# A change to a kernel

A Trainium2 kernel in raw Bass. Each change is traced through the code before it is run; then its result is given, and at the end why.

## The inputs

From the reference program:

~~~python
D_MODEL = 1024
BATCH = 1
SEQ = 512
DEPTH = 1
CHUNK = 64
CONV_CH = 512
CONV_WIDTH = 31
HG_HEADS = 4
HG_DK = 128
HG_DV = 128
HG_WIDTH = HG_HEADS * HG_DK
SB_HEADS = 8
SB_DH = 64
SB_WIDTH = SB_HEADS * SB_DH
N_BRANCH = 3
D_FF = 4 * D_MODEL
QBLK = 128
EPS = 1e-6
IN_SIZES = (CONV_CH, CONV_CH, HG_WIDTH, HG_WIDTH, HG_HEADS * HG_DV, HG_HEADS * HG_DV,
            SB_WIDTH, SB_WIDTH, SB_WIDTH, N_BRANCH * D_MODEL)
D_IN = int(sum(IN_SIZES))
SPLIT_IDX = [int(v) for v in np.cumsum(IN_SIZES)[:-1]]
_first_inputs = first_inputs
_narrow_inputs = first_inputs
DEPTH_2 = 2
N_HEADS = 8
HEAD_DIM = 128
D_ATTN = N_HEADS * HEAD_DIM
Q_BLOCK = 128
FORGET_BIAS = 2.0
D_RNN = D_MODEL
N_RNN_BLOCKS = 16
RNN_BLOCK = D_RNN // N_RNN_BLOCKS
CONV_WIDTH_2 = 4
LRU_C = 8.0
D_FF_2 = 2816
NORM_EPS = 1e-6
N_IN = 3 * D_ATTN + N_HEADS + 2 * D_RNN + 2 * D_MODEL
_drawn_inputs = setup_inputs
def setup_inputs(seed=0):
    out = dict(first_inputs(seed))
    for name, value in second_inputs(seed + 1).items():
        if name != "x":
            out[name + "_2"] = value
    return out
def setup_inputs(seed=0):
    import zlib
    import numpy as np
    out = dict(_drawn_inputs(seed))
    spreads = {}
    factors = {'gate_b': 4.997,
     'conv_ln_b': 3.172,
     'sb_qn_g': 4.384,
     'sb_kn_g': 3.059,
     'ffn1_norm_2': 4.953,
     'mix_norm_2': 4.656,
     'q_norm_2': 8.0,
     'k_norm_2': 8.0,
     'conv_b_2': 2.959,
     'lru_b_a_2': 8.0,
     'lru_b_x_2': 8.0,
     'ffn2_norm_2': 5.709}
    for name, (base, spread) in spreads.items():
        noise = np.random.default_rng([zlib.crc32(name.encode()), seed]).standard_normal(out[name].shape)
        drawn = base * np.exp(spread * noise) if base else spread * noise
        out[name] = __import__('jax').numpy.asarray(drawn.astype(out[name].dtype))
    for name, factor in factors.items():
        out[name] = (out[name] * factor).astype(out[name].dtype)
    return out
~~~

## The kernel

This version passes the check below. Parts that the changes do not touch are left out, as marked.

~~~python
from contextlib import ExitStack, contextmanager
import concourse.bass as bass
from concourse import mybir
F32 = mybir.dt.float32
F32R = mybir.dt.float32r
I8 = mybir.dt.int8
ALU = mybir.AluOpType
ACT = mybir.ActivationFunctionType
AX_X = mybir.AxisListType.X
P = 128
S = 512
D = 1024
KT = D // P
TT = S // P
RING = 3
# ... lines 16 to 18 left out
MOD_RING = 8
MOD_FIRST = 2 * KT
MOD_STEP = 4
CONV_CH = 512
CT = CONV_CH // P
TAPS = 31
PAD = TAPS - 1
HG_HEADS = 4
SB_HEADS = 8
SB_DH = 64
MLP_CHUNKS = 4 * D // (2 * P)
LAYERS = 2
# ... lines 31 to 33 left out
PLAIN = 3
# ... lines 35 to 37 left out
MLP_FAST, MLP_TILES = MLP_CHUNKS - MLP_PLAIN, 7
TOK = S // 2
# ... lines 40 to 43 left out
PAST = [sum(n * g for n, g in zip(TRIPS[:k], GROUP)) for k in range(PARTS + 1)]
LOWERED = [sum(n * g for n, g in zip(TRIPS[:k], LOWS)) for k in range(PARTS + 1)]
LRU_C = 8.0
EPS = 1e-6
# ... lines 48 to 54 stand in the diff
UNITS = sum(SEGMENTS)
LEAD = 2
assert len(SEGMENTS) == PARTS + 1
PAR1 = {}
for _name, _n in (("mod_b", MODS), ("norm1_g", KT), ("gate_b", 3 * KT), ("conv_w", TAPS * CT), ("conv_b", CT),
                  ("ln_g", CT), ("ln_b", CT), ("lb", HG_HEADS), ("hg_g", 1), ("sbq_g", 1), ("sbk_g", 1), ("norm2_g", KT)):
    PAR1[_name] = (sum(n for _, n in PAR1.values()), _n)
N_PAR1 = sum(n for _, n in PAR1.values())
PAR2 = {}
for _name, _n in (("ffn1_g", KT), ("mix_g", KT), ("ffn2_g", KT), ("b_q", KT), ("b_k", KT), ("b_v", KT), ("b_f", 1), ("b_xr", KT),
                  ("b_gr", KT), ("b_ga", KT), ("b_gn", KT), ("q_g", 1), ("k_g", 1), ("conv_w", TAPS_2 * KT), ("conv_b", KT),
                  ("b_a", KT), ("b_x", KT), ("lam", KT)):
    PAR2[_name] = (sum(n for _, n in PAR2.values()), _n)
# ... lines 68 to 73 left out
        self.shift = 0
    def at(self, more=0):
        value = self.n + more
        for register, per in self.turns:
            value = register * per + value
        return value
    def widen(self):
        self.ring, self.shift = WIDE, (2 - self.n) % WIDE
# ... lines 82 to 107 left out
        self.part = Count()
# ... lines 109 to 114 left out
        self.relu_sq = Count()
# ... lines 116 to 118 left out
        self.hid = Count()
# ... lines 120 to 124 left out
        self.par = Count()
# ... lines 126 to 130 left out
        self.rt = Count()
# ... lines 132 to 138 left out
        self.sq = Count()
        self.split = Count()
# ... lines 141 to 153 left out
                      self.rounded, "rt": self.rt, "sc": self.sc, "scaled": self.scaled, "scan": self.scan, "spl": self.spl, "singles": self.singles, "sq": self.sq, "split": self.split, "sums": self.sums, "squares": self.squares, "t": self.t, "tiles": self.tiles, "turn":
# ... lines 155 to 157 left out
    before = {k: v.n for k, v in counts.named.items()}
# ... lines 159 to 171 left out
def build(nc, x_t, c_row, par1, par2, lru, forget, mod_w, first, stream, cum_rows, out_t):
    with ExitStack() as ctx:
        def sb(name, shape, dt=F32):
            return ctx.enter_context(nc.sbuf_tensor(name, shape, dt))
        def sem(name):
            return ctx.enter_context(nc.semaphore(name))
        ps = ctx.enter_context(nc.psum_tensor("ps", [P, 8, S], F32))
        raw = sb("raw", [P, RING, D])
        w_hi = sb("w_hi", [P, RING, D], F32R)
        w_lo = sb("w_lo", [P, RING, D], F32R)
        a_hi, a_lo = sb("a_hi", [P, KT, S], F32R), sb("a_lo", [P, KT, S], F32R)
        b_hi, b_lo = sb("b_hi", [P, KT, S], F32R), sb("b_lo", [P, KT, S], F32R)
        xres = sb("xres", [P, KT, S])
        params = sb("params", [P, max(N_PAR1, N_PAR2)])
        cols = sb("cols", [P, 128])
# ... lines 187 to 191 left out
        before = sb("before", [P, P])
# ... lines 193 to 195 left out
        sgate = sb("sgate", [P, 2, S])
# ... lines 197 to 200 left out
        with ExitStack() as under:
# ... lines 202 to 204 left out
            q11_hi, t_hi = overlay("q11_hi", [P, 4, TOK]), overlay("t_hi", [P, 4, 4, TOK])
# ... lines 206 to 217 left out
        def par(table, name, i=0, n=1):
            at, size = table[name]
            assert i + n <= size
            return params[:, at + i:at + i + n]
        modp = cols[:, 8:56]
        scale1 = cols[:, 56:64]
        scale2 = cols[:, 64:72]
# ... lines 225 to 235 left out
        rt, tt, sq_sum = area(N0, S), area(N0 + S, 2, S), area(N0 + 3 * S, S)
# ... lines 237 to 295 left out
        def attn_gate(m):
            return area(qkv_at[0] + m * S, S) if m < QKV // S else sgate[:, m - QKV // S, :]
# ... lines 298 to 301 left out
        fast_own = [area(ARENA - BRANCH + i * D, D) for i in range(3)]
        gate_s23, up_s23, both_s4 = (area(ARENA - BRANCH + i * D, D) for i in range(3, 6))
        assert 6 * D <= BRANCH and 4 * S + 2 * 5 * 4 * TOK <= N0
        FS = 4 * S + 2 * 5 * 4 * TOK
# ... lines 306 to 311 stand in the diff
        x_part_loaded = [sem(f"x_part_loaded{i}") for i in range(4)]
        first_loaded = [sem(f"first_loaded{k}") for k in range(KT)]
        masks_ready, c_spread = sem("masks_ready"), sem("c_spread")
        even_squares, pair_squares, first_summed, first_rt, x_scaled, first_ready = (
            sem("even_squares"), sem("pair_squares"), sem("first_summed"), sem("first_rt"), sem("x_scaled"), sem("first_ready"))
        mod_loaded = [sem(f"mod_loaded{i}") for i in range(MOD_RING)]
        late_loaded = [sem(f"late_loaded{i}") for i in range(2)]
        raw_loaded = [sem(f"raw_loaded{i}") for i in range(RING)]
        mod_used, mod_ready, c_ready, consts_ready = sem("mod_used"), sem("mod_ready"), sem("c_ready"), sem("consts_ready")
        hi_ready, lo_ready = sem("hi_ready"), sem("lo_ready")
        tiles_done, act_evacuated, dve_evacuated, aux_evacuated = (
            sem("tiles_done"), sem("act_evacuated"), sem("dve_evacuated"), sem("aux_evacuated"))
        tile_scaled = sem("tile_scaled")
        sq_ready, x_sq_ready, x_sq_added = sem("sq_ready"), sem("x_sq_ready"), sem("x_sq_added")
        square_full, square_split = sem("square_full"), sem("square_split")
        stat_done, rt_ready, normalised = sem("stat_done"), sem("rt_ready"), sem("normalised")
        t_ready, op_rounded, op_ready, hidden_ready = sem("t_ready"), sem("op_rounded"), sem("op_ready"), sem("hidden_ready")
        conv_ready, mean_done, centred = sem("conv_ready"), sem("mean_done"), sem("centred")
        gelu_ready, lru_scanned = sem("gelu_ready"), sem("lru_scanned")
        keep_asked, keep_ready, log_asked, log_ready = sem("keep_asked"), sem("keep_ready"), sem("log_asked"), sem("log_ready")
        decay_asked, decay_ready, level_ready, level_done, level_merged, head_done = (
            sem("decay_asked"), sem("decay_ready"), sem("level_ready"), sem("level_done"), sem("level_merged"), sem("head_done"))
        z_done, z_read, log1p_ready, sp_ready, arg_done, diag_ready, a_ready, sigmoid_ready = (
            sem("z_done"), sem("z_read"), sem("log1p_ready"), sem("sp_ready"), sem("arg_done"), sem("diag_ready"), sem("a_ready"),
            sem("sigmoid_ready"))
        spl_logged, spl_ready = (
            sem("spl_logged"), sem("spl_ready"))
        f_asked, f_logged, cum_ready, cum_stored, cum_spread = (
            sem("f_asked"), sem("f_logged"), sem("cum_ready"), sem("cum_stored"), sem("cum_spread"))
        gates_done, lru_ready, root_asked, root_ready = sem("gates_done"), sem("lru_ready"), sem("root_asked"), sem("root_ready")
        halves_turned = sem("halves_turned")
        forget_loaded = sem("forget_loaded")
        fast_loaded = [sem(f"fast_loaded{j}") for j in range(6)]
# ... lines 345 to 350 stand in the diff
        first_copied = sem("first_copied")
        xn_ready, xn_rounded, turns_made, turns_rounded, turns_ready = (
            sem("xn_ready"), sem("xn_rounded"), sem("turns_made"), sem("turns_rounded"), sem("turns_ready"))
        scores_done, max_ready, exp_ready, probs_ready, turned, turned_copied = (
            sem("scores_done"), sem("max_ready"), sem("exp_ready"), sem("probs_ready"), sem("turned"), sem("turned_copied"))
# ... lines 356 to 361 left out
        def fast_units(part):
            if part == 0:
                w1, w2, d1, d2 = mlp_raw
                return [w1, w2, mlp_s23, mlp_s4, d1, d2]
            g1, g2, u1, u2, d1, d2 = fast_raw(part)
# ... lines 367 to 373 stand in the diff
        @block.sync
        def _(sp):
            def load_x(i):
                sp.dma_start(xres[:, 2 * i:2 * i + 2, :], x_t[:, 2 * i:2 * i + 2, :]).then_inc(x_part_loaded[i], 16)
# ... lines 378 to 448 left out
        def _(pool):
# ... lines 450 to 503 left out
            pool.memset(cols[:, 127:128], 0.0).then_inc(masks_ready, 1)
            def low(to, of, hi, pieces=4, half=None):
                for q in range(pieces):
                    at = slice(q * D // pieces, (q + 1) * D // pieces)
                    last = pool.tensor_tensor(to[:, at], of[:, at], hi[:, at].bitcast(F32), ALU.subtract)
                    if half is not None and 2 * q + 2 == pieces:
                        last.then_inc(half, 1)
                return last
            def low_run(first, end):
                n = first
                while n < end:
                    turns = (end - n) // RING
                    if n % RING == 0 and turns:
                        with pool.Fori(n // RING, n // RING + turns) as i:
                            for s in range(RING):
                                pool.wait_ge(hi_ready, i * RING + (s + 1))
                                low(w_lo[:, s, :], raw[:, s, :], w_hi[:, s, :]).then_inc(lo_ready, 1)
                        n += turns * RING
                    else:
                        s = n % RING
                        pool.wait_ge(hi_ready, n + 1)
                        low(w_lo[:, s, :], raw[:, s, :], w_hi[:, s, :]).then_inc(lo_ready, 1)
                        n += 1
            def low_turns(part, k):
                pool.wait_ge(turns_rounded, part * 4 + k + 1)
                flat = [v[:, k, :, :].rearrange("p a b -> p (a b)") for v in (t_lo, t_hi)]
                low(flat[0], x_turns[k], flat[1]).then_inc(turns_ready, 1)
# ... lines 531 to 537 stand in the diff
                with pool.Fori(0, TRIPS[part]) as i:
                    for j, of in enumerate(fast_units(part)):
                        s = (end + j) % RING
                        pool.wait_ge(fast_hi, i * LOWS[part] + (LOWERED[part] + j + 1))
                        if part == 0 and j == 3:
                            pool.tensor_tensor(w_lo[:, s, 0:S], of, w_hi[:, s, 0:S].bitcast(F32), ALU.subtract).then_inc(fast_lo, 1)
                        else:
                            low(w_lo[:, s, :], of, w_hi[:, s, :], 2, down_half if part == 0 and j == 4 else None).then_inc(fast_lo, 1)
            low_run(n, UNITS)
        @block.tensor
        def _(pe):
            c = Counts()
            def mm3(out, hi, lo, x_hi, x_lo, start, stop):
                pe.matmul(out, lo, x_hi, start=start, stop=False)
                pe.matmul(out, hi, x_lo, start=False, stop=False)
                return pe.matmul(out, hi, x_hi, start=False, stop=stop)
            def unit():
                pe.wait_ge(lo_ready, c.units.at(1))
                c.units.n += 1
                return (c.units.n - 1) % RING
# ... lines 558 to 561 left out
            def bank_v():
                need(pe, dve_evacuated, c.dve.at(1 - c.dve.ring))
                c.dve.n += 1
                return 2 + (c.dve.n - 1 + c.dve.shift) % c.dve.ring
            def tile(last):
                last.then_inc(tiles_done, 1)
                c.tiles.n += 1
# ... lines 569 to 641 left out
            def x_stats():
                need(pe, rt_ready, c.rt.at(0))
                need(pe, aux_evacuated, c.aux.at(0))
                need(pe, lru_scanned, c.scan.at(-1))
                pe.wait_ge(x_sq_added, c.sums.at(KT - 2))
                pe.matmul(ps[:, 7, :], ones_p, sq_sum, start=True, stop=False).then_inc(stat_done, 1)
                pe.wait_ge(x_sq_ready, c.squares.at(KT))
                pe.matmul(ps[:, 7, :], ones_p, tt[:, (KT - 1) % 2, :], start=False, stop=True).then_inc(stat_done, 1)
                c.sums.n += KT - 2
                c.squares.n += KT
                c.sq.n += 2
                c.rt.n += 1
            def split_stats():
                need(pe, rt_ready, c.rt.at(0))
                need(pe, aux_evacuated, c.aux.at(0))
                need(pe, lru_scanned, c.scan.at(-1))
                pe.wait_ge(square_split, c.split.at(1))
                minus_ones = neg_tri[:, 0:1].to_broadcast([P, P])
                pe.matmul(ps[:, 7, :], minus_ones, sq_lo, start=True, stop=False)
                pe.matmul(ps[:, 7, :], minus_ones, sq_hi, start=False, stop=True).then_inc(stat_done, 1)
                c.split.n += 1
                c.sq.n += 1
                c.rt.n += 1
# ... lines 665 to 812 left out
            def sb_pair(g, last_outs):
# ... lines 814 to 855 left out
                if g == 0:
                    pe.wait_ge(op_ready, c.op.at(0))
# ... lines 858 to 867 left out
            pe.wait_ge(normalised, c.rt.at(0))
# ... lines 869 to 871 left out
            c.dve.widen()
            for g in range(4):
                project_half(0, None, g == 0)
            c.op.n += 4
# ... lines 876 to 889 stand in the diff
                s = (c.units.n + j) % RING
                for k in range(4):
                    w = slice(half * 4 * P + k * P, half * 4 * P + k * P + P)
                    x_hi, x_lo = operand(k)
                    last = mm3(out, w_hi[:, s, w], w_lo[:, s, w], x_hi, x_lo, k == 0, k == 3)
                last.then_inc(fast_done, 1)
            def turn(n):
                return lambda k: (t_hi[:, k, n, :], t_lo[:, k, n, :])
# ... lines 898 to 904 left out
            def mlp_chunk(first):
                left, right = slice(0, TOK), slice(TOK, S)
                x, z, y, w = UP_BANKS
                if first:
                    pe.wait_ge(act_evacuated, c.act.at(0))
# ... lines 910 to 1025 left out
            def lru_gates(pair):
# ... lines 1027 to 1037 left out
                def quarter(t, rows, turned):
                    cols = rows if not turned else low if rows == high else high
# ... lines 1040 to 1147 left out
        def _(act):
            c = Counts()
            table = ["none"]
            def logs():
                if table[0] != "logs":
                    act.preload_act_table_set("natural_log_exp_and_others")
                    table[0] = "logs"
            def round_unit(slot, loaded):
                act.wait_ge(raw_loaded[slot], loaded)
                act.activation(w_hi[:, slot, :], raw[:, slot, :], ACT.Copy).then_inc(hi_ready, 1)
            def tick(ahead=0):
                need(act, tiles_done, c.tiles.at(ahead))
                round_unit((c.units.n + LEAD) % RING, c.units.quarter(LEAD))
                c.units.n += 1
            def evacuate(out, func, bias=0.0, scale=1.0):
                act.wait_ge(tiles_done, c.tiles.at(1))
                act.activation(out, ps[:, c.act.n % 2, :], func, bias=bias, scale=scale).then_inc(act_evacuated, 1)
# ... lines 1165 to 1168 left out
            def evacuate_scaled(out, func, bias=0.0):
                act.wait_ge(tile_scaled, c.scaled.at(1))
                act.activation(out, ps[:, c.act.n % 2, :], func, bias=bias).then_inc(act_evacuated, 1)
                if func != ACT.Identity:
                    table[0] = "evicted"
                c.scaled.n += 1
                c.tiles.n += 1
                c.act.n += 1
# ... lines 1177 to 1185 stand in the diff
                act.activation(spare_square(c.sq.n), tile, ACT.Square).then_inc(sq_ready, 1)
                c.sq.n += 1
            def full_square(tile):
                need(act, square_split, c.split.at(0))
                act.activation(sq_sum, tile, ACT.Square).then_inc(square_full, 1)
                c.split.n += 1
                c.sq.n += 1
            def inverse_rms(n, late=0, sign=1.0):
                logs()
                act.wait_ge(stat_done, c.sq.at(-late))
                need(act, normalised, c.rt.at(0))
                act.activation(rt, ps[:, 7, :], ACT.Ln, bias=eps_col, scale=sign / n)
                act.drain()
                act.activation(rt, rt, ACT.Exp, scale=-0.5).then_inc(rt_ready, 1)
                c.rt.n += 1
            def round_tiles(dst, ks, shift=None):
                need(act, tiles_done, c.tiles.at(0))
                for k in ks:
                    act.wait_ge(t_ready, c.t.at(1))
                    t = tt[:, c.t.n % 2, :]
                    if shift is None:
                        act.activation(dst[:, k, :], t, ACT.Copy).then_inc(op_rounded, 1)
                    else:
                        act.activation(dst[:, k, :], t, ACT.Identity, bias=shift[:, k:k + 1]).then_inc(op_rounded, 1)
                    c.t.n += 1
            def x_square(k):
                if k >= 2:
                    act.wait_ge(x_sq_added, c.sums.at(max(k - 2, 1)))
                act.activation(tt[:, k % 2, :], xres[:, k, :], ACT.Square).then_inc(x_sq_ready, 1)
                if k == KT - 1:
                    c.sums.n += KT - 2
# ... lines 1217 to 1419 left out
            for g in range(4):
# ... lines 1421 to 1431 left out
                if g == 3:
# ... lines 1433 to 1437 left out
                    act.activation(b_hi[:, 3, :], sb_out[:, 3, :], ACT.Copy).then_inc(op_rounded, 1)
                act.drain()
                act.activation(sgate[:, :, :], sgate[:, :, :], ACT.Sigmoid).then_inc(sigmoid_ready, 1)
# ... lines 1441 to 1444 left out
            def round_merged(merged, k, passed):
                act.wait_ge(dve_evacuated, c.dve.at(k + 1 - passed))
                act.activation(a_hi[:, k, :], merged[:, k, :], ACT.Copy).then_inc(op_rounded, 1)
            for g in range(4):
                tick()
                if g < 2:
                    half = (hg_q, hg_v)[g]
                    act.activation(half, half, ACT.Sigmoid).then_inc(sigmoid_ready, 1)
                    table[0] = "evicted"
                pass_v(2)
                if g:
                    round_merged(xres, 2 * g - 2, 2 * g + 2)
                    round_merged(xres, 2 * g - 1, 2 * g + 2)
            tick()
            for k in (KT - 2, KT - 1):
                round_merged(xres, k, KT)
            def project_v(n):
# ... lines 1462 to 1484 stand in the diff
                tick(ahead=1)
                tick(ahead=2)
                inverse_rms(D, sign=-1.0)
            def raw_after_project(g):
                logs()
                for m in range(KT):
# ... lines 1491 to 1500 stand in the diff
                logs()
# ... lines 1502 to 1514 stand in the diff
            def load_layer(layer):
                act.wait_ge(op_ready, c.op.at(0))
                act.dma_start(params[:, 0:N_PAR2], par2[layer]).then_inc(par_loaded, 16)
                act.dma_start(arena[:, 0:2 * KT * HALF], lru[layer]).then_inc(lru_loaded, 16)
                act.dma_start(forget_w[:, :, :], forget[layer]).then_inc(forget_loaded, 16)
            c.op.n += KT + 4 + HG_HEADS + 4 + KT
            act.wait_ge(op_ready, c.op.at(0))
            act.dma_start(xres[:, :, :], x_t).then_inc(x_loaded, 16)
            final_project()
            norm(b_hi, modp[:, 3 * KT:4 * KT])
            c.op.n += KT
            def down():
# ... lines 1527 to 1537 stand in the diff
                    act.drain()
                    relu_square(half, m)
                c.hid.n += 2
            def round_turns(k):
                act.wait_ge(turns_made, 4 * c.part.n + k + 1)
                act.activation(t_hi[:, k, :, :].rearrange("p a b -> p (a b)"), x_turns[k], ACT.Copy).then_inc(turns_rounded, 1)
            def mlp_round(j, chunk):
                raw_at = {0: 0, 1: 1, 4: 2, 5: 3}
                if j in raw_at:
                    act.wait_ge(mlp_loaded[raw_at[j]], c.mlp_raw.at(16 * chunk + 16))
                if j in (1, 2, 3):
                    act.wait_ge(mlp_summed, c.mlp_sums.at(4 * chunk + {1: 2, 2: 4, 3: 4}[j]))
                slot, n = (ENDS[0] + j) % RING, S if j == 3 else D
                act.activation(w_hi[:, slot, 0:n], fast_units(0)[j], ACT.Copy).then_inc(fast_hi, 1)
            def mlp_chunk(last):
# ... lines 1553 to 1566 left out
                act.wait_ge(hidden_ready, c.hid.at(0))
                for m in (1, 0):
                    act.wait_ge(mlp_ready, c.mlp_ready.at(2 - m))
                    act.activation(sgate[:, m, :], ps[:, UP_BANKS[2 * m], :], ACT.Relu).then_inc(mlp_relu, 1)
# ... lines 1571 to 1577 left out
                pass_v(4)
                act.wait_ge(tiles_done, c.tiles.at(0))
                next_unit(2)
                if not last:
                    for m in range(2):
                        relu_square(0, m)
                c.fast.n += MLP_TILES
                c.mlp_raw.n += 16
# ... lines 1586 to 1604 stand in the diff
            act.wait_ge(tiles_done, c.tiles.at(0))
            mlp_round(2, 0)
            with loop(act, MLP_FAST - 1, c, fast=MLP_TILES, mlp_raw=16, mlp_sums=4, mlp_ready=2, hid=2, tiles=8, dve=8):
                mlp_chunk(False)
# ... lines 1609 to 1611 left out
            raw_after_down("ffn1_g")
            c.conv.n += 1
            def gate_tiles(ticks, beside=lambda m: None):
# ... lines 1615 to 1620 left out
            def round_xn(k):
                act.wait_ge(xn_ready, 4 * (c.part.n - 1) + k + 1)
                act.activation(q11_hi[:, k, :], x_turns[k][:, 0:TOK], ACT.Copy)
                act.activation(a_hi[:, 4 + k, :], x_turns[k][:, S:2 * S], ACT.Copy).then_inc(xn_rounded, 1)
            def fast_round(j, chunk):
                raw_at = {0: 0, 1: 1, 3: 2, 4: 3, 7: 4, 8: 5}
                if j in raw_at:
                    act.wait_ge(fast_loaded[raw_at[j]], c.fast_raw.at(16 * chunk + 16))
                if j in (1, 2, 6):
                    act.wait_ge(gate_summed, c.gate_sums.at(4 * chunk + {1: 2, 2: 4, 6: 4}[j]))
# ... lines 1631 to 1762 left out
            def queries_keys_values(g, beside, ticked=False):
                for n in range(4):
# ... lines 1765 to 1767 left out
                    dst, name = ((q_h, "b_q"), (k_h, "b_k"))[n // 2]
                    dst = dst[g % 2][:, n % 2, :]
# ... lines 1770 to 1796 left out
            def recurrent_in(t, j, scaled=False):
                if t == 0:
                    need(act, conv_ready, c.conv.at(0))
                (evacuate_scaled if scaled else evacuate)(xr[:, t, TAPS_2 - 1:TAPS_2 - 1 + S], ACT.Identity,
                                                          bias=par(PAR2, "b_xr", 2 * j + t))
# ... lines 1802 to 1919 left out
        def _(dve):
            c = Counts()
            def v_tile():
                dve.wait_ge(tiles_done, c.tiles.at(1))
                c.tiles.n += 1
                c.dve.n += 1
                return ps[:, 2 + (c.dve.n - 1 + c.dve.shift) % c.dve.ring, :]
            def pass_a(n=1):
                c.tiles.n += n
                c.act.n += n
            def low_part(dst, src_hi, tile):
                dve.wait_ge(op_rounded, c.rounded.at(1))
# ... lines 1932 to 1939 left out
            def split_square():
# ... lines 1941 to 1943 left out
                dve.tensor_tensor(sq_lo, sq_sum, sq_hi.bitcast(F32), ALU.subtract).then_inc(square_split, 1)
                c.sq.n += 1
            def split_full_square():
                dve.wait_ge(square_full, c.split.at(1))
                c.split.n += 1
                split_square()
            def split_sum():
                dve.wait_ge(x_sq_ready, c.squares.at(KT))
# ... lines 1952 to 1961 stand in the diff
                bank = ps[:, c.act.n % 2, :]
                dve.tensor_tensor(bank, bank, rt, ALU.mult).then_inc(tile_scaled, 1)
                c.tiles.n += 1
                c.act.n += 1
            def take_rt():
                c.squares.n += KT
                dve.wait_ge(rt_ready, c.rt.at(1))
                c.rt.n += 1
            def norm(hi, lo, scale, shift=None, beside=None):
                def scaled(k):
                    ins = dve.scalar_tensor_tensor(tt[:, (c.t.n + k) % 2, :], xres[:, k, :], scale[:, k:k + 1], rt, ALU.mult, ALU.mult)
                    return ins.then_inc(t_ready, 1)
                scaled(0)
                dve.drain()
                for k in range(KT):
                    if beside:
                        beside(k)
                    if k + 1 < KT:
                        scaled(k + 1)
                    elif beside is None:
                        dve.memset(cols[:, 126:127], 0.0).then_inc(normalised, 1)
                    t = tt[:, (c.t.n + k) % 2, :]
                    if shift is None:
                        low_part(lo[:, k, :], hi[:, k, :], t).then_inc(op_ready, 1)
                    else:
                        dve.wait_ge(op_rounded, c.rounded.at(1))
                        c.rounded.n += 1
                        dve.scalar_tensor_tensor(lo[:, k, :], t, shift[:, k:k + 1], hi[:, k, :].bitcast(F32), ALU.add, ALU.subtract
                                                 ).then_inc(op_ready, 1)
                    dve.drain()
                c.t.n += KT
# ... lines 1993 to 2015 left out
            for n in range(MOD_FIRST):
                unit, u = mod_stage[:, n % MOD_RING, :], n // 2 if n % 2 else KT + n // 2
# ... lines 2018 to 2151 left out
            def end(head, following, beside):
# ... lines 2153 to 2208 left out
            def later_unit(u):
                unit = late_stage[u % 2]
# ... lines 2211 to 2245 left out
            for g in range(4):
                pass_a(4)
                sb_pair(g)
                if g == 3:
                    for k in range(TT):
                        low_part(b_lo[:, k, :], b_hi[:, k, :], sb_out[:, k, :]).then_inc(op_ready, 1)
                dve.wait_ge(sigmoid_ready, HG_HEADS + g + 1)
# ... lines 2253 to 2257 left out
            def gated_split(merged, gate, sigmoids=None):
                for m in range(KT):
# ... lines 2260 to 2262 left out
                    if m:
                        low_part(a_lo[:, m - 1, :], a_hi[:, m - 1, :], merged[:, m - 1, :]).then_inc(op_ready, 1)
                dve.drain()
                low_part(a_lo[:, KT - 1, :], a_hi[:, KT - 1, :], merged[:, KT - 1, :]).then_inc(op_ready, 1)
            gated_split(xres, sb_gate, HG_HEADS + 5)
            dve.wait_ge(x_loaded, 16)
            def add_tile(m, scale):
                y = v_tile()
                dve.scalar_tensor_tensor(xres[:, m, :], y, scale, xres[:, m, :], ALU.mult, ALU.add).then_inc(dve_evacuated, 1)
            def add_tiles(scales, squares=False, beside=lambda n: None):
                for n, (m, scale) in enumerate(scales):
                    if squares and m == KT - 1:
                        add_square(m - 1)
                    add_tile(m, scale)
# ... lines 2277 to 2300 stand in the diff
                dve.tensor_copy(a_hi[:, n, :], t)
                dve.drain()
                dve.tensor_tensor(a_lo[:, n, :], t, a_hi[:, n, :].bitcast(F32), ALU.subtract).then_inc(hidden_ready, 1)
            def mlp_up(half, passed=False):
# ... lines 2305 to 2313 stand in the diff
                    dve.wait_ge(relu_squared, c.relu_sq.at(1))
                    c.relu_sq.n += 1
                    n = 2 * half + m
                    dve.tensor_tensor(a_lo[:, n, :], t, a_hi[:, n, :].bitcast(F32), ALU.subtract).then_inc(hidden_ready, 1)
            def turn_step(k, n):
                x_1a, x_1b, x_2a, x_2b = (x_turns[k][:, i * TOK:i * TOK + TOK] for i in range(4))
                dve.drain()
                if n == 0:
                    dve.tensor_tensor(x_1a, x_1b, x_1a, ALU.subtract)
                if n == 1:
                    dve.tensor_tensor(x_1b, x_2b, x_1b, ALU.subtract)
                if n == 2:
                    dve.tensor_tensor(x_2b, x_2b, x_1a, ALU.subtract)
                if n == 3:
                    dve.tensor_tensor(x_2a, x_2a, x_2b, ALU.subtract).then_inc(turns_made, 1)
# ... lines 2329 to 2331 left out
            def whole_x(k, i):
                dve.tensor_tensor(x_turns[k][:, i * S:i * S + S], b_hi[:, 4 * i + k, :].bitcast(F32), b_lo[:, 4 * i + k, :].bitcast(F32), ALU.add)
            def mlp_turns(k):
                whole_x(k, 0)
                whole_x(k, 1)
                turn_sums(k)
# ... lines 2338 to 2372 left out
            def mlp_step(half, m, step):
# ... lines 2374 to 2378 left out
                if step == 1:
                    dve.wait_ge(relu_squared, c.relu_sq.at(m + 1))
                    dve.tensor_tensor(a_lo[:, n, :], t, a_hi[:, n, :].bitcast(F32), ALU.subtract).then_inc(hidden_ready, 1)
            def mlp_chunk(last):
# ... lines 2383 to 2385 left out
                def beside(n):
# ... lines 2387 to 2398 left out
                c.fast_lo.n += LOWS[0]
                c.relu.n += 2
                c.copied.n += 1
                c.relu_sq.n += 2
# ... lines 2403 to 2417 stand in the diff
                    dve.wait_ge(turns_ready, 3)
                if n < 4:
                    mlp_sum(n, 0)
            dve.drain()
            c.tiles.n += 2
            add_tiles(mlp_out, beside=first_sums)
            mlp_up(0, True)
            dve.drain()
            with loop(dve, MLP_FAST - 1, c, fast=MLP_TILES, mlp_raw=16, fast_lo=LOWS[0], relu=2, copied=1, relu_sq=2, tiles=8, dve=8):
                mlp_chunk(False)
            mlp_chunk(True)
# ... lines 2429 to 2435 stand in the diff
                scale_tile()
                beside(1)
                for m in range(2):
                    dve.drain()
                    y = v_tile()
                    dve.tensor_tensor(y, y, rt, ALU.mult)
                    dve.drain()
                    dve.wait_ge(act_evacuated, c.act.at(m - 1))
                    t = tt[:, m, :]
                    dve.tensor_tensor(t, sgate[:, m, :], y, ALU.mult).then_inc(dve_evacuated, 1)
# ... lines 2446 to 2611 left out
            def mask_own(g):
                blocks = own_bias[:, g % 2, :, :].rearrange("p h (j t) -> p (h j) t", t=P)
                bias = key_bias[:, 2 * g:2 * g + 2, :].rearrange("p h (j t) -> p (h j) t", t=P)
# ... lines 2615 to 2668 left out
                    dve.tensor_scalar(forget_w[:, k, :], forget_w[:, k, :], par(PAR2, "mix_g", k), None, ALU.mult)
# ... lines 2670 to 2682 left out
            def forget_terms():
# ... lines 2684 to 2686 left out
                dve.memset(cols[:, 126:127], 0.0).then_inc(normalised, 1)
            def forget_logits():
                f_tile = v_tile()
                dve.tensor_scalar(f_row, f_tile[0:HEADS, :], par(PAR2, "b_f")[0:HEADS, :], None, ALU.add).then_inc(dve_evacuated, 1)
                dve.drain()
                dve.memset(cols[:, 126:127], 0.0).then_inc(f_asked, 1)
# ... lines 2693 to 2700 left out
            def beside_norm(k):
                if k == 0:
                    conv4(0)
                if k in (1, 2):
                    y = v_tile()
                    dve.tensor_tensor(gr[:, 0, k - 1, :], y, rt, ALU.mult).then_inc(dve_evacuated, 1)
# ... lines 2707 to 2709 left out
            for layer in range(LAYERS):
                c.dve.ring = WIDE
                take_rt()
                ffn_up(0)
# ... lines 2714 to 2720 stand in the diff
                scale_tile()
                norm(a_hi, a_lo, par(PAR2, "mix_g", 0, KT), beside=beside_norm)
                conv4(1)
                forget_terms()
                pass_a()
                y = v_tile()
                dve.tensor_copy(gr[:, 1, 1, :], y).then_inc(dve_evacuated, 1)
# ... lines 2728 to 2744 left out
                for m in range(0, KT, 2):
                    if m:
                        pass_a(2)
                    dve.wait_ge(act_evacuated, c.act.at(0))
# ... lines 2749 to 2757 left out
                for n in range(STEPS):
                    attend(3, n)
                    if n % 2 == 0:
                        pass_a()
                pass_a(KT - (STEPS + 1) // 2)
                dve.wait_ge(act_evacuated, c.act.at(0))
# ... lines 2764 to 2777 stand in the diff
def kernel(**inputs):
    import numpy as np
    import concourse.bacc as bacc
    from concourse.bass_utils import run_bass_kernel_spmd as run
# ... lines 2782 to 2784 left out
    def units(w):
        return w.reshape(KT, P, -1, P).transpose(2, 1, 0, 3).reshape(-1, P, D)
# ... lines 2787 to 2824 left out
        at = 3 * D + HEADS
# ... lines 2826 to 2877 left out
~~~

## The check

Each version is built for the chip and then run in the instruction-level simulator with its race detector on. The run must end, and the outputs must be finite and agree with the reference within bounds. A version can fail by a data race, a semaphore race, a deadlock, NaN or inf, wrong values, a read of memory that it has not written, or a refusal by the build. The simulator fills memory that was never written with NaN and refuses most reads of bytes that still belong to an earlier tile.

## Change 1, to the kernel above

~~~diff
--- before.py
+++ after.py
@@ -48,7 +48,7 @@
 NEG = -1e30
 LEVELS = (256, 128, 64, 32, 16, 8, 4, 2, 1)
 STEPS = 8 + 3
-V_TILES = (4 + 4 * 2 * 3 + 8 + 8 * MLP_CHUNKS) + LAYERS * (2 * 10 * PLAIN + 5 + 8 + 8 + 8 + 8)
+V_TILES = (4 + 4 * 2 * 3 + 8 + 2 + 8 * MLP_CHUNKS) + LAYERS * (2 * 10 * PLAIN + 5 + 8 + 8 + 8 + 8)
 FIRST = 4
 MIXER = 16 + 24 + 16 + 16 + 8
 SEGMENTS = [(60 - FIRST + 12 + 8) + 4 * MLP_PLAIN - 2] + [2 + 6 * PLAIN - 2, 2 + MIXER + 6 * PLAIN - 2] * LAYERS + [2]
@@ -306,6 +306,7 @@
         assert FS + 6 * TOK <= N0
         gate_m1, up_m1, gate_u4, up_u4, sum_u2, sum_u3 = (area(FS + i * TOK, TOK) for i in range(6))
         x_turns = [gate_s23, up_s23, both_s4, area(2 * S, D)]
+        shift_split, shift_bias = t_hi[:, 0, 0, 0:2 * KT].rearrange("p (k n) -> p k n", n=2), cols[:, 120:122]
         neg_cum_f = row_tile[0:HEADS, :]
         f_row, f_abs, f_quads = probs[0:HEADS, 0, :], probs[0:HEADS, 1, :], probs[:, 1, :]
         c_loaded, par_loaded, x_loaded, lru_loaded, out_stored = sem("c_loaded"), sem("par_loaded"), sem("x_loaded"), sem("lru_loaded"), sem("out_stored")
@@ -345,6 +346,7 @@
         mlp_loaded = [sem(f"mlp_loaded{j}") for j in range(4)]
         mlp_summed, mlp_copied, mlp_ready, mlp_relu = sem("mlp_summed"), sem("mlp_copied"), sem("mlp_ready"), sem("mlp_relu")
         down_half, relu_squared = sem("down_half"), sem("relu_squared")
+        raw_read, raw_scaled = sem("raw_read"), sem("raw_scaled")
         fast_hi, fast_lo, fast_done = sem("fast_hi"), sem("fast_lo"), sem("fast_done")
         gate_summed, up_summed = sem("gate_summed"), sem("up_summed")
         gate_ready, gate_silu, up_read, down_read = sem("gate_ready"), sem("gate_silu"), sem("up_read"), sem("down_read")
@@ -367,7 +369,7 @@
             return [g1, g2, gate_s23, u1, u2, up_s23, both_s4, d1, d2]
         def fast_banks(part):
             return [2 + (FAST_BANK[part] + i) % WIDE for i in range(4)]
-        FAST_BANK = (None, 0, 0, 2, 0)
+        FAST_BANK = (None, 2, 2, 0, 2)
         UP_BANKS = [0, 1, 6, 7]
         DOWN_ORDER = (2, 3, 1, 0, 1, 0, 2, 3)
         block = ctx.enter_context(nc.Block())
@@ -531,7 +533,7 @@
             n = 0
             for part in range(PARTS):
                 end = ENDS[part]
-                for stop, k in zip((end - 5, end - 2, end - 1, end) if part else (end - 5, end - 4, end - 1, end), range(4)):
+                for stop, k in zip((end - 5, end - 2, end - 1, end) if part else (end - 3, end - 2, end, end), range(4)):
                     low_run(n, stop)
                     low_turns(part, k)
                     n = stop
@@ -876,14 +878,35 @@
             project_merged()
             for m in range(2, KT):
                 project(bank_v())
-            x_stats()
+            def shift_product(s, n):
+                out = ps[:, 6, 2 * n:2 * n + 2]
+                for k in range(KT):
+                    w = slice(k * P, k * P + P)
+                    pe.matmul(out, w_lo[:, s, w], shift_split[:, k, :], start=k == 0, stop=False)
+                    last = pe.matmul(out, w_hi[:, s, w], shift_split[:, k, :], start=False, stop=k == KT - 1)
+                return last
+            def project_raw(n):
+                bank, s = bank_v(), unit()
+                for k in range(KT):
+                    if n == 0:
+                        pe.wait_ge(op_ready, c.op.at(k + 1))
+                    w = slice(k * P, k * P + P)
+                    last = mm3(ps[:, bank, :], w_hi[:, s, w], w_lo[:, s, w], b_hi[:, k, :], b_lo[:, k, :], k == 0, k == KT - 1)
+                    if n == 1:
+                        last.then_inc(raw_read, 1)
+                tile(shift_product(s, n))
             def mlp_up():
                 project(bank_a(), of=OF_B)
                 project(bank_a(), of=OF_B)
             c.dve.ring = WIDE
+            project_raw(0)
+            split_stats()
+            project_raw(1)
+            c.op.n += KT
             project_fresh(bank_a(), bank_a(), of=OF_B)
             for chunk in range(1, MLP_PLAIN):
-                mlp_up()
+                if chunk > 1:
+                    mlp_up()
                 down((chunk - 1) % 2)
             def fast_product(out, j, half, operand):
                 pe.wait_ge(fast_lo, c.fast_lo.at(j + 1))
@@ -1177,9 +1200,9 @@
             def pass_v(n=1):
                 c.tiles.n += n
                 c.dve.n += n
-            def raw_hi(g, m, passed):
+            def raw_hi(scale, m, passed):
                 act.wait_ge(dve_evacuated, c.dve.at(m + 1 - passed))
-                act.activation(b_hi[:, m, :], xres[:, m, :], ACT.Identity, scale=par(PAR2, g, m)).then_inc(op_rounded, 1)
+                act.activation(b_hi[:, m, :], xres[:, m, :], ACT.Identity, scale=scale).then_inc(op_rounded, 1)
                 c.op.n += 1
             def square(tile):
                 need(act, stat_done, c.sq.at(-1))
@@ -1462,23 +1485,45 @@
                 for m in range(n):
                     tick()
                     pass_v()
+            def relu_square(half, m):
+                act.activation(a_hi[:, 2 * half + m, :], sgate[:, m, :], ACT.Square).then_inc(relu_squared, 1)
             def final_project():
                 logs()
                 for m in range(KT):
                     if m:
                         tick()
                     pass_v()
-                    if m >= 2:
-                        act.wait_ge(dve_evacuated, c.dve.at(-2))
-                        x_square(m - 2)
+                    if m:
+                        raw_hi(scale2[:, m - 1:m], m - 1, m + 1)
+                        x_square(m - 1)
+                raw_hi(scale2[:, KT - 1:KT], KT - 1, KT)
+                x_square(KT - 1)
+                tick()
             def norm(dst, shift):
-                logs()
-                for k in range(KT - 2, KT):
-                    act.wait_ge(dve_evacuated, c.dve.at(k + 1 - KT))
-                    x_square(k)
-                c.sq.n += 2
-                inverse_rms(D)
-                round_tiles(dst, range(KT), shift)
+                c.split.n += 1
+                c.sq.n += 1
+                inverse_rms(D, sign=-1.0)
+                pass_v()
+                tick()
+                def round_tile(k):
+                    act.wait_ge(raw_read, k + 1)
+                    round_tiles(dst, [k], shift)
+                def raw_relu(m):
+                    act.wait_ge(raw_scaled, m + 1)
+                    act.activation(sgate[:, m, :], sgate[:, m, :], ACT.Relu, bias=shift_bias[:, m:m + 1])
+                    act.drain()
+                    relu_square(0, m)
+                round_tile(0)
+                round_tile(1)
+                raw_relu(0)
+                for k in range(2, 5):
+                    round_tile(k)
+                raw_relu(1)
+                pass_v()
+                tick()
+                for k in range(5, KT):
+                    round_tile(k)
+                c.hid.n += 2
             def raw_rms():
                 c.split.n += 1
                 c.sq.n += 1
@@ -1491,10 +1536,10 @@
                     tick()
                     pass_v()
                     if m:
-                        raw_hi(g, m - 1, m + 1)
+                        raw_hi(par(PAR2, g, m - 1), m - 1, m + 1)
                         x_square(m - 1)
                 tick()
-                raw_hi(g, KT - 1, KT)
+                raw_hi(par(PAR2, g, KT - 1), KT - 1, KT)
                 x_square(KT - 1)
                 raw_rms()
             def raw_after_down(g):
@@ -1502,13 +1547,13 @@
                 tick()
                 pass_v(4)
                 for m in range(3):
-                    raw_hi(g, m, 4)
+                    raw_hi(par(PAR2, g, m), m, 4)
                 tick()
                 pass_v(4)
                 for m in range(3, 7):
-                    raw_hi(g, m, KT)
+                    raw_hi(par(PAR2, g, m), m, KT)
                 tick()
-                raw_hi(g, 7, KT)
+                raw_hi(par(PAR2, g, 7), 7, KT)
                 for k in range(KT):
                     x_square(k)
                 raw_rms()
@@ -1527,11 +1572,10 @@
                 for u in range(2):
                     tick()
                     pass_v(4)
-            def relu_square(half, m):
-                act.activation(a_hi[:, 2 * half + m, :], sgate[:, m, :], ACT.Square).then_inc(relu_squared, 1)
-            def mlp_up(half, beside=lambda m: None):
+            def mlp_up(half, beside=lambda m: None, ticked=False):
                 for m in range(2):
-                    tick()
+                    if m or not ticked:
+                        tick()
                     beside(m)
                     need(act, hidden_ready, c.hid.at(0))
                     evacuate(sgate[:, m, :], ACT.Relu)
@@ -1586,19 +1630,19 @@
                 c.mlp_sums.n += 4
                 c.mlp_ready.n += 2
                 c.hid.n += 2
-            mlp_up(0)
-            mlp_up(1, lambda m: round_turns(0) if m == 0 else None)
+            mlp_up(1, ticked=True)
             load_layer(0)
             tick()
-            round_turns(1)
             pass_v(4)
             tick()
+            round_turns(0)
             pass_v(4)
-            mlp_up(0, lambda m: round_turns(2) if m == 0 else None)
+            mlp_up(0, lambda m: round_turns(1) if m == 0 else None)
             for u in range(2):
                 need(act, tiles_done, c.tiles.at(0))
                 mlp_round(u, 0)
                 if u == 0:
+                    round_turns(2)
                     round_turns(3)
                 c.units.n += 1
                 pass_v(4)
@@ -1952,10 +1996,10 @@
                 dve.tensor_tensor(sq_sum, sq_sum, tt[:, (KT - 1) % 2, :], ALU.add)
                 dve.drain()
                 split_square()
-            def raw_low(g, m):
+            def raw_low(scale, m):
                 dve.wait_ge(op_rounded, c.rounded.at(1))
                 c.rounded.n += 1
-                dve.scalar_tensor_tensor(b_lo[:, m, :], xres[:, m, :], par(PAR2, g, m), b_hi[:, m, :].bitcast(F32), ALU.mult, ALU.subtract
+                dve.scalar_tensor_tensor(b_lo[:, m, :], xres[:, m, :], scale, b_hi[:, m, :].bitcast(F32), ALU.mult, ALU.subtract
                                          ).then_inc(op_ready, 1)
             def scale_tile():
                 dve.wait_ge(tiles_done, c.tiles.at(1))
@@ -2277,24 +2321,36 @@
                     beside(n)
                     if squares and 0 < m < KT - 1:
                         add_square(m - 1)
-            def add_raw(scales, g, each):
+            def add_raw(scales, col, each):
                 for m, scale in scales:
                     add_tile(m, scale)
                     dve.drain()
                     if m:
-                        raw_low(g, m - 1)
+                        raw_low(col(m - 1), m - 1)
                         if each:
                             add_square(m - 1)
-                raw_low(g, KT - 1)
+                raw_low(col(KT - 1), KT - 1)
                 if not each:
                     for k in range(KT - 1):
                         add_square(k)
                 split_sum()
-            c.sq.n += 3 * HG_HEADS + CT + 2
-            add_tiles([(m, modp[:, 2 * KT + m:2 * KT + m + 1]) for m in range(KT)], True)
+            c.sq.n += 3 * HG_HEADS + CT
+            shift = modp[:, 3 * KT:4 * KT]
+            dve.tensor_copy(shift_split[:, :, 0:1].rearrange("p k n -> p (k n)"), shift)
             dve.drain()
+            dve.tensor_tensor(shift_split[:, :, 1:2].rearrange("p k n -> p (k n)"), shift,
+                              shift_split[:, :, 0:1].rearrange("p k n -> p (k n)").bitcast(F32), ALU.subtract)
+            add_raw([(m, modp[:, 2 * KT + m:2 * KT + m + 1]) for m in range(KT)], lambda m: scale2[:, m:m + 1], True)
             take_rt()
-            norm(b_hi, b_lo, scale2, modp[:, 3 * KT:4 * KT])
+            def scale_raw(m):
+                y = v_tile()
+                dve.tensor_tensor(shift_bias[:, m:m + 1], ps[:, 6, 2 * m:2 * m + 1], ps[:, 6, 2 * m + 1:2 * m + 2], ALU.add)
+                dve.tensor_tensor(sgate[:, m, :], y, rt, ALU.mult).then_inc(dve_evacuated, 1)
+                dve.drain()
+                dve.memset(cols[:, 126:127], 0.0).then_inc(raw_scaled, 1)
+            scale_raw(0)
+            norm(b_hi, b_lo, scale2, shift, lambda k: scale_raw(1) if k == 4 else None)
+            dve.memset(cols[:, 126:127], 0.0).then_inc(normalised, 1)
             def hidden(part, m, t):
                 n = 2 * part + m
                 dve.drain()
@@ -2305,9 +2361,9 @@
                 for m in range(2):
                     if passed:
                         c.act.n += 1
+                        dve.wait_ge(act_evacuated, c.act.at(0))
                     else:
-                        pass_a()
-                    dve.wait_ge(act_evacuated, c.act.at(0))
+                        dve.wait_ge(relu_squared, c.relu_sq.at(1))
                     t = tt[:, m, :]
                     dve.tensor_tensor(t, sgate[:, m, :], sgate[:, m, :], ALU.mult)
                     dve.drain()
@@ -2403,15 +2459,19 @@
             mlp_out = [(m, modp[:, 5 * KT + m:5 * KT + m + 1]) for m in range(KT)]
             ffn_out = [(m, 0.5) for m in range(KT)]
             c.dve.ring = WIDE
-            mlp_turns(0)
-            mlp_up(0)
-            mlp_turns(1)
-            whole_x(2, 0)
-            whole_x(2, 1)
+            mlp_up(0, False)
+            def first_turns(n):
+                k, n = n // 4, n % 4
+                if n < 2:
+                    whole_x(k, n)
+                else:
+                    turn_step(k, 2 * n - 4)
+                    turn_step(k, 2 * n - 3)
             dve.drain()
             c.tiles.n += 2
-            add_tiles(mlp_out, beside=lambda n: turn_step(2, n - 2) if 2 <= n < 6 else None)
+            add_tiles(mlp_out, beside=first_turns)
             mlp_up(1, True)
+            mlp_turns(2)
             mlp_turns(3)
             def first_sums(n):
                 if n == 0:
@@ -2429,7 +2489,7 @@
             c.part.n += 1
             dve.wait_ge(par_loaded, 32)
             dve.drain()
-            add_raw(mlp_out, "ffn1_g", False)
+            add_raw(mlp_out, lambda m: par(PAR2, "ffn1_g", m), False)
             def ffn_up(half, beside=lambda n: None):
                 scale_tile()
                 beside(0)
@@ -2714,7 +2774,7 @@
                 layer_columns(layer)
                 ffn_chunks("ffn1_g")
                 dve.memset(xr[:, :, 0:TAPS_2 - 1], 0.0)
-                add_raw(ffn_out, "mix_g", False)
+                add_raw(ffn_out, lambda m: par(PAR2, "mix_g", m), False)
                 c.dve.ring = 2
                 take_rt()
                 scale_tile()
@@ -2764,14 +2824,14 @@
                 gated_split(merged2, attn_gate)
                 dve.drain()
                 c.dve.widen()
-                add_raw([(m, 1.0) for m in range(KT)], "ffn2_g", True)
+                add_raw([(m, 1.0) for m in range(KT)], lambda m: par(PAR2, "ffn2_g", m), True)
                 c.dve.ring = WIDE
                 take_rt()
                 ffn_up(0)
                 ffn_chunks("ffn2_g")
                 if layer + 1 < LAYERS:
                     dve.wait_ge(par_loaded, 32 + 16 * (layer + 1))
-                    add_raw(ffn_out, "ffn1_g", False)
+                    add_raw(ffn_out, lambda m: par(PAR2, "ffn1_g", m), False)
                 else:
                     add_tiles(ffn_out)
             assert c.dve.at(0) == V_TILES, c.dve.n
~~~

### Trace

1. The hunks, in order.
 - V_TILES gains 2.
 - `shift_split` is an alias of the first 16 elements of `t_hi[:, 0, 0]`, and `shift_bias` is `cols[:, 120:122]`.
 - Semaphores `raw_read` and `raw_scaled` are new.
 - FAST_BANK moves by 2 for parts 1 to 4.
 - Pool's part-0 stops become end-3, end-2, end, end.
 - PE: `x_stats()` is replaced by `project_raw(0)`, `split_stats()`, `project_raw(1)`. `shift_product` writes bank 6, columns 2n and 2n+1. The `mlp_up` of chunk 1 is dropped.
 - ACT: `raw_hi` takes a scale. `final_project` and `norm` are rewritten, with `raw_relu` added. The turns and three ticks move.
 - DVE: `raw_low` and `add_raw` take columns. The shift is split, `scale_raw` is added, and `mlp_up` and the turns move.

2. Tile and bank counts. The two raw tiles go through `bank_v`, so DVE banks advance by 2 and ACT tiles fall by 2. FAST_BANK 0,0,2,0 becoming 2,2,0,2 fits a shift of 2 in a ring of four, and V_TILES +2 fits too. The ACT bank parity is unchanged, because two tiles were removed. This closes.

3. Weight units. Call the raw units 0 and 1. The next are 2,3 (up), 4,5 (down), 6,7 (up) and 8,9 (down). The old ACT code ticked four times in the first two `mlp_up` calls. The new code ticks once at the end of `final_project`, twice in `norm` and once in `mlp_up(1, ticked=True)`. That is four again, so the count closes.

4. Do the Pool turns deadlock? Pool lowers units up to 6, then waits for `turns_rounded` 1. ACT has already rounded unit 7 and runs `round_turns(0)` after the first half of the down product. DVE has made turn 0 by `first_turns(3)`. Turn 1 is made at n=7, and ACT rounds it after unit 8. Units 8 and 9 precede turns 2 and 3, whose `mlp_turns` follow `mlp_up(1, True)`. There is no cycle.

5. Statistics. `add_raw(..., True)` adds the squares, and `split_sum` increments `square_split`. `split_stats` multiplies by minus ones, and ACT uses `sign=-1.0`. PE, ACT and DVE each count one square here: DVE's old `+2` disappears and `split_square` adds 1. ACT increments `c.split`. This closes.

6. `b_hi` is overwritten while PE uses it. The first writer is `raw_hi`. PE reads it in `project_raw(0)` and then `project_raw(1)`, whose last product of each k increments `raw_read`. `round_tile(k)` waits for `raw_read >= k+1` before writing `b_hi[:, k]`. DVE writes `b_lo[:, k]` only after `op_rounded` from that write, so both halves are covered for k=0, 4 and 7.

7. ACT and DVE in `norm`. ACT rounds 0 and 1, then waits for `raw_scaled` 1, which was given before the norm. It rounds 2, 3 and 4, where t_4 is issued by DVE at k=3. DVE at k=4 runs `scale_raw(1)` and waits only for PE's second tile. ACT then passes `raw_scaled` 2. No cycle appears. The `normalised` increment lost through `beside` is restored after the norm.

8. `shift_split`. DVE copies, drains, subtracts, and reaches `op_ready` only after more drains. PE waits for `op_ready` at k=0 to 7 before the shift product. `round_turns(0)` overwrites the same bytes only after tiles that follow both products. What `t_hi` overlays, and whether columns 120 and 121 are free, is in lines left out.

9. Hidden values. `relu_square(0, m)` writes `a_hi[:, m]`, and DVE waits for `relu_squared`, forms the low part and increments `hidden_ready`. ACT's `c.hid.n += 2` holds back the next `sgate` write until both are done. Closed.

10. Operands of `scale_raw`. `tensor_tensor(shift_bias..., ps[:, 6, 2m], ps[:, 6, 2m+1], ALU.add)` has two tensor inputs in PSUM. The Trainium skill's page on PSUM says a VectorE instruction may take at most one, and that trn2 reads the second as zeros without an error. The lost term is `W·shift_lo`, the rounding remainder of the shift. That is small and perhaps within bounds. Whether the build refuses the form is not shown.

11. Bank 6 between the two products. PE issues product 0 in columns 0:2, then `split_stats`, then 24 matmuls, then product 1 in columns 2:4, with `start=True` on its first matmul. DVE reads columns 0 and 1 in `scale_raw(0)`, after `tiles_done` and `take_rt`. Which wait orders product 1 after that read?
 - `bank_v()` for the second tile waits for `c.dve.at(1 - ring)`, several tiles back, not the raw tile.
 - `unit()` waits for `lo_ready` of unit 1, which was rounded in `final_project`, before `rt`.
 - `op_ready` is waited for only when n == 0.
 - `split_stats` waits on the earlier `rt_ready`, not on this read.
 None of them depends on `scale_raw(0)`. The reverse order is also absent, since DVE waits only for the first tile.

12. Effect of that gap. The columns differ, but the bank and the quadrants are the same. The Trainium skill's page on PSUM says a TensorE write and a VectorE read of one bank and quadrant collide whatever the columns, and that the guard must be by bank. It adds that `first_mm` clears the bits of the whole bank, so product 1 acts on the region of product 0. By estimate DVE reads soon after Ln and Exp, while PE is still in the 24 matmuls, so the two may not coincide in time. That is timing and not an order.

13. `scale_raw(1)` waits for the second tile, and the next PE outputs are in banks 0, 1 and the DVE ring, so that read has no printed neighbour in bank 6.

14. Weighing. Unit counts, turns, statistics and `b_hi` reuse all close. The fault present on every schedule is the missing order between `scale_raw(0)`'s read of bank 6 and PE's second `shift_product`, and a race detector would be expected to report it first. The two PSUM inputs rank second, as a refusal or a small error. A detector that judges only the actual times could let the version through, so the forecast is a data race with moderate confidence.

Verdict before the run: it fails with a data race (chance of passing: 36 in 100).

### Result

The version was refused by the build.

~~~text
AssertionError: 
  line 549, in build: @block.tensor
  line 1169, in _: ffn()
  line 981, in ffn: fast_chunk(True)
  line 998, in fast_chunk: assert (c.dve.n + c.dve.shift) % WIDE == FAST_BANK[c.part.n - 1]
~~~

## Trying a fix

The assertion in `fast_chunk`, reached through `ffn()`, compares PE's ring position with `FAST_BANK`; the message prints neither values nor part. Step 2 closed this too early. `widen()` sets `shift` to `(2 - n) % WIDE`, so the position is 2 there whatever `n` was. The two raw tiles follow the first `widen`: part 1 starts at 2 + 2, and three plain ups of two tiles and two downs of eight before the assertion bring 26, which is 2. DVE widens again before each layer's `ffn2_g` product, and PE likely does so in left-out lines. Part 2 stands at 2 + 8 + 22, which is 0; part 3 at 0 + 8 + 22, which is 2; part 4 again at 0. The hunk moved parts 2 to 4 as well. The repair restores those three entries and keeps part 1 at 2, because the table must match the ring, whose tiles are placed correctly.

~~~diff
--- before.py
+++ after.py
@@ -370,5 +370,5 @@
         def fast_banks(part):
             return [2 + (FAST_BANK[part] + i) % WIDE for i in range(4)]
-        FAST_BANK = (None, 2, 2, 0, 2)
+        FAST_BANK = (None, 2, 0, 2, 0)
         UP_BANKS = [0, 1, 6, 7]
         DOWN_ORDER = (2, 3, 1, 0, 1, 0, 2, 3)
~~~

With 2, 0, 2, 0 every part agrees with the recounted ring position, and `fast_banks` then names the banks that the fast chunks should use. `V_TILES` is untouched. The stopped build had not reached ACT or DVE, so their counts are untested. Two earlier suspicions remain: the two PSUM inputs in `scale_raw`, and the missing order in bank 6 between its read and the second `shift_product`. The columns differ, so a detector that goes by bytes would accept the latter. Chance of passing: 66 in 100.

The patched version was refused by the build.

~~~text
AssertionError: tensor_tensor: in0 and in1 cannot both be in PSUM; an instruction reads at most one non-scalar input from PSUM (copy one to SBUF first)
  line 2935, in kernel: build(nc, *args, cum_rows, out)
  line 1963, in build: @block.vector
  line 2351, in _: scale_raw(0)
  line 2347, in scale_raw: dve.tensor_tensor(shift_bias[:, m:m + 1], ps[:, 6, 2 * m:2 * m + 1], ps[:, 6, 2 * m + 1:2 * m + 2], ALU.add)
~~~

### A second try, on top of the first

The run shows that the first fault is gone: PE's block now builds, and DVE's block stops at a fault which it hid. Step 10 found this one. `scale_raw(0)` gives `tensor_tensor` two inputs, `ps[:, 6, 2 * m:2 * m + 1]` and its neighbour, both in PSUM; the message allows one non-scalar input. The lines are new in the change. The two columns are adjacent, so `reduce_sum` along `AX_X` takes them as one input of two elements and gives the same sum, with no scratch tile. The same lines carry step 11's gap: the second `shift_product` writes bank 6 with nothing ordering it after this read, which is also unsafe by bank on the chip. `raw_scaled` 1 comes after DVE's drain, so PE waits for it before that product.

~~~diff
--- before.py
+++ after.py
@@ -895,4 +895,6 @@
                     if n == 1:
                         last.then_inc(raw_read, 1)
+                if n == 1:
+                    pe.wait_ge(raw_scaled, 1)
                 tile(shift_product(s, n))
             def mlp_up():
@@ -2345,5 +2347,5 @@
             def scale_raw(m):
                 y = v_tile()
-                dve.tensor_tensor(shift_bias[:, m:m + 1], ps[:, 6, 2 * m:2 * m + 1], ps[:, 6, 2 * m + 1:2 * m + 2], ALU.add)
+                dve.reduce_sum(shift_bias[:, m:m + 1], ps[:, 6, 2 * m:2 * m + 2], axis=AX_X)
                 dve.tensor_tensor(sgate[:, m, :], y, rt, ALU.mult).then_inc(dve_evacuated, 1)
                 dve.drain()
~~~

The reduction has one PSUM input, so the refusal should go. The new wait closes no cycle: `raw_scaled` 1 needs the first raw tile and `rt_ready`, and PE has issued that tile and `split_stats` before it waits. The `raw_read` increments also come before it. No count changes. What remains open is the rest of DVE's and ACT's blocks, the free state of columns 120 and 121, and the bytes under `t_hi`. Chance of passing: 72 in 100.

The patched version passed the check.

The pass confirms the corrected `FAST_BANK` and the single PSUM input of `reduce_sum`; the patched version was not run on a chip. Both refusals are cured. The wait on `raw_scaled` was not tested alone; it gives up the overlap of the second `shift_product` with `scale_raw(0)`. The last forecast leaves "the rest of DVE's and ACT's blocks" open, but the build had passed ACT's block before DVE's. Part 1's count and PE's second `widen` rested partly on left-out lines.

## Why change 1 failed

The table has to repeat what the ring counter computes, and only code between the added tiles and the next `widen()` sees their offset. That rule comes from the printed `widen`. Before the change the entries 0, 0, 2, 0 matched it. Part 1 still passes the assertion in the failing version, so part 2 is the first that stops the build.

The second fault has its own rule: a VectorE instruction takes at most one tensor input from PSUM. The build enforces it, and the Trainium skill's page on PSUM says that trn2 reads the second as zeros.

On a chip. The build refuses this version, so no program exists and nothing reaches a chip.

The trace in hindsight. Step 2 went wrong. It says "FAST_BANK 0,0,2,0 becoming 2,2,0,2 fits a shift of 2 in a ring of four" and closes, without running `widen`. The old table was a hint: parts 2 and 4, which both follow a `widen` within their layer, hold the same value 0.

Step 10 was right about the two inputs, and the second run answered its open question: the build refuses the form. Step 14 ranked a race first, although both refusals come before any simulation. The missing order of steps 11 and 12 agrees with the printed code and the Trainium skill's page on PSUM, but no run showed it as a failure, and the patched version closes it with a wait.

To carry over. When added tiles advance a ring counter and a table of expected ring positions is moved to match, recompute each entry through every call that resets the offset, such as `widen`. Only entries between the added tiles and the next reset can move.
